# A change to a kernel

A Trainium2 kernel in raw Bass. Each change is traced through the code before it is run; then its result is given, and at the end why.

## The inputs

From the reference program:

~~~python
D_MODEL = 1024
BATCH = 1
SEQ = 512
DEPTH = 2
N_A_LAYERS = DEPTH // 2
N_B_LAYERS = DEPTH - N_A_LAYERS
PLE_DIM = 256
NORM_EPS = 1e-6
DN_HEADS = 8
DN_DK = 128
DN_DV = 128
DN_CONV = 4
DN_CHUNK = 64
DN_QK = DN_HEADS * DN_DK
DN_V = DN_HEADS * DN_DV
DN_IN = 2 * DN_QK + 2 * DN_V + 2 * DN_HEADS
DIL_CONFIGS = ((128, 1), (512, 4), (2048, 16))
N_ATT_GROUPS = len(DIL_CONFIGS)
HEAD_DIM = 128
Q_PER_GROUP = 4
KV_PER_GROUP = 2
Q_REP = Q_PER_GROUP // KV_PER_GROUP
ATT_BLOCK = 128
ALIBI_MAX = 8.0
Q_WIDTH = N_ATT_GROUPS * Q_PER_GROUP * HEAD_DIM
KV_WIDTH = N_ATT_GROUPS * 2 * KV_PER_GROUP * HEAD_DIM
ATT_OUT = Q_PER_GROUP * HEAD_DIM
MOE_GROUPS = 4
MOE_EXPERTS_PER_GROUP = 8
MOE_EXPERTS = MOE_GROUPS * MOE_EXPERTS_PER_GROUP
MOE_TOPK = 2
MOE_HIDDEN = 512
MOE_BLOCK = 128
kernel_name = 'yoco_deltanet_dilated_hmoe'
~~~

The reference program's inputs, by name, type and shape:

~~~text
x: float32 [1, 512, 1024]
p: float32 [2, 1, 512, 256]
a_norm: float32 [1, 1024]
a_w_in: float32 [1, 1024, 4112]
a_conv: float32 [1, 4, 3072]
a_A_log: float32 [1, 8]
a_dt_bias: float32 [1, 8]
a_o_norm: float32 [1, 128]
a_w_out: float32 [1, 1024, 1024]
kv_norm: float32 [1024]
w_kv: float32 [1024, 1536]
k_norm: float32 [3, 128]
b_norm: float32 [1, 1024]
b_w_q: float32 [1, 1024, 1536]
b_q_norm: float32 [1, 3, 128]
b_w_out: float32 [1, 512, 1024]
ffn_norm: float32 [2, 1024]
w_router_group: float32 [2, 1024, 4]
b_router_group: float32 [2, 4]
w_router_expert: float32 [2, 1024, 32]
b_router_expert: float32 [2, 32]
w1: float32 [2, 32, 1024, 512]
w3: float32 [2, 32, 1024, 512]
w2: float32 [2, 32, 512, 1024]
ple_norm: float32 [2, 1024]
w_ple_gate: float32 [2, 1024, 1024]
w_ple_proj: float32 [2, 256, 1024]
~~~

## The kernel

This version passes the check below. Parts that the changes do not touch are left out, as marked.

~~~python
from contextlib import ExitStack
import concourse.bass as bass
from concourse import mybir
import numpy as np
F32 = mybir.dt.float32
BF16 = mybir.dt.bfloat16
F32R = mybir.dt.float32r
I32 = mybir.dt.int32
ACT = mybir.ActivationFunctionType
ALU = mybir.AluOpType
AX = mybir.AxisListType
P = 128
D = 1024
SEQ = 512
NT = SEQ // P
DC = D // P
HALF = 512
EPS = 1e-6
PLE = 256
HEADS, DK = 8, 128
# ... lines 21 to 96 left out
def prefetch_experts(sp, k, layer, slots=range(RING)):
# ... lines 98 to 128 left out
def store_rows(sp, k, layer, tiles, settled):
    for t in tiles:
        sp.wait_ge(*settled[t])
        sp.dma_start(k.rows[layer][t * P:(t + 1) * P, :], k.H[:, t, :]).then_inc(k.s_rows, 16)
# ... lines 133 to 138 left out
def gate(k, layer, half):
# ... lines 140 to 146 left out
def norm_semaphores(k, tag):
    s = Net()
    (s.ss, s.var, s.std, s.rstd, s.turned, s.xnT, s.xnT_odd) = (
        k.sem(f"{tag}_{name}") for name in ("ss", "var", "std", "rstd", "turned", "xnT", "xnT_odd"))
# ... lines 151 to 155 left out
def norm_chunk(pe, s, c):
    pe.wait_ge(s.xnT_odd if c % 2 else s.xnT, c // 2 + 1)
def norm_scalar(act, k, s, gain, fresh=True, meanwhile=None, banks=DC):
# ... lines 159 to 162 left out
    for c in range(1, DC, 2):
        act.wait_ge(s.turned, c + 1)
        act.activation(k.xnT[:, c, :], k.bank[c % banks][:, :], ACT.Copy, scale=gain[:, c:c + 1]).then_inc(s.xnT_odd, 1)
def norm_scalar_rows(act, k, s, arrived=None, tiles=range(0, NT, 2)):
    for t in tiles:
        if arrived:
            act.wait_ge(*arrived[t])
        act.activation(k.xn[:, t, :], k.H[:, t, :], ACT.Square, accum_out=k.ss[:, t:t + 1]).then_inc(s.ss, 1)
    act.wait_ge(s.var, 1)
    act.activation(k.std[:, :], k.var[:, :], ACT.Sqrt).then_inc(s.std, 1)
    act.wait_ge(s.rstd, 1)
    for t in range(1, NT, 2):
        act.activation(k.xn[:, t, :], k.H[:, t, :], ACT.Copy, scale=k.rstd[:, t:t + 1]).then_inc(s.xn_odd, 1)
def load_sqrt_table(act, k):
    act.activation(k.scrap[:, :], k.eps, ACT.Sqrt)
def norm_vector(dve, k, s, gain, fresh=True, banks=DC):
    if fresh:
        norm_vector_rows(dve, k, s)
    for c in range(0, DC, 2):
        dve.wait_ge(s.turned, c + 1)
        dve.tensor_scalar(k.xnT[:, c, :], k.bank[c % banks][:, :], gain[:, c:c + 1], None,
                          ALU.mult).then_inc(s.xnT, 1)
def norm_vector_rows(dve, k, s, arrived=None, tiles=range(1, NT, 2)):
# ... lines 186 to 192 left out
    dve.tensor_scalar(k.var[:, :], k.ss[:, :], 1.0 / D, EPS, ALU.mult, ALU.add).then_inc(s.var, 1)
    dve.wait_ge(s.std, 1)
    dve.reciprocal(k.rstd[:, :], k.std[:, :]).then_inc(s.rstd, 1)
    dve.wait_ge(s.rstd, 1)
    for t in range(0, NT, 2):
        dve.tensor_scalar(k.xn[:, t, :], k.H[:, t, :], k.rstd[:, t:t + 1], None, ALU.mult).then_inc(s.xn, 1)
def squares_scalar(act, k, s, t, out):
    act.activation(out, k.H[:, t, :], ACT.Square, accum_out=k.ss[:, t:t + 1]).then_inc(s.ss, 1)
# ... lines 201 to 203 left out
def variance(dve, k, s, by_scalar, by_vector):
    dve.wait_ge(s.ss_odd, by_vector)
    dve.wait_ge(s.ss, by_scalar)
    dve.tensor_scalar(k.var[:, :], k.ss[:, :], 1.0 / D, EPS, ALU.mult, ALU.add).then_inc(s.var, 1)
# ... lines 208 to 210 left out
def inverse_deviation(dve, k, s):
    dve.wait_ge(s.std, 1)
    dve.reciprocal(k.rstd[:, :], k.std[:, :]).then_inc(s.rstd, 1)
def raw_chunk_scalar(act, k, s, c, gain, banks):
    act.wait_ge(s.turned, c + 1)
    act.activation(k.xnT[:, c, :], k.bank[c % banks][:, :], ACT.Copy, scale=gain[:, c:c + 1]).then_inc(s.xnT_odd, 1)
def raw_chunk_vector(dve, k, s, c, gain, banks):
    dve.wait_ge(s.turned, c + 1)
    dve.tensor_scalar(k.xnT[:, c, :], k.bank[c % banks][:, :], gain[:, c:c + 1], None, ALU.mult).then_inc(s.xnT, 1)
# ... lines 220 to 259 left out
def raw_chunk(act, k, g, n):
    act.wait_ge(g.turned, n + 1)
    c = TURNED[n]
    act.activation(undivided(k, c), k.bank[c][:, :], ACT.Copy, scale=k.g_a[:, c:c + 1]).then_inc(g.raw, 1)
def input_scalar(act, k, g):
    for t in range(0, NT, 2):
        act.wait_ge(*g.x[t])
        act.activation(input_squares(k, t), k.H[:, t, :], ACT.Square, accum_out=k.ss[:, t:t + 1]).then_inc(g.ss, 1)
# ... lines 268 to 274 left out
def input_vector(dve, k, g):
# ... lines 276 to 281 left out
    dve.tensor_scalar(k.var[:, :], k.ss[:, :], 1.0 / D, EPS, ALU.mult, ALU.add).then_inc(g.var, 1)
    dve.wait_ge(g.std, 1)
    dve.reciprocal(k.rstd[:, :], k.std[:, :]).then_inc(g.rstd, 1)
    dve.wait_ge(g.rstd, 1)
    dve.wait_ge(g.ident, 16)
    for t in range(NT):
        dve.tensor_scalar(diagonal(k)[:, t, :], k.ident, k.rstd[:, t:t + 1], None, ALU.mult).then_inc(g.diag, 1)
# ... lines 289 to 291 left out
    for c in range(DC):
        dve.wait_ge(g.raw, TURNED.index(c) + 1)
        dve.tensor_tensor(k.xnT[:, c, :], undivided(k, c), deviations_row(k), ALU.mult).then_inc(g.xnT, 1)
# ... lines 295 to 306 left out
        last = pe.matmul(k.bank[ROW_CHUNK][:, t * P:(t + 1) * P], k.ones, diagonal(k)[:, t, :], start=True, stop=True)
    last.then_inc(g.spread, 1)
def input_chunk(pe, g, c):
    pe.wait_ge(g.xnT, c + 1)
# ... lines 311 to 318 left out
        last = pe.matmul(k.bank[2 + j][part_of(j), :], k.w_ab[:, c, :], k.xnT[:, c, :], start=(c < PARTS),
                         stop=(c >= DC - PARTS), skip_group_check=True)
# ... lines 321 to 326 left out
        last = pe.matmul(k.bank[2][:, t * 2 * HEADS:(t + 1) * 2 * HEADS], k.by_gate[:, t * P:(t + 1) * P], k.folded[:, :],
                         start=True, stop=True)
    last.then_inc(g.ab, 1)
def gates_pool(pool, k, g):
# ... lines 331 to 333 left out
    for j in range(1, PARTS):
        if j > 1:
            pool.wait_ge(g.folds, j - 1)
        pool.tensor_tensor(k.folded[:, :], first, k.ident[:, part_of(j)], ALU.add).then_inc(g.folds, 1)
# ... lines 338 to 343 left out
def gates_scalar(act, k, g):
# ... lines 345 to 356 left out
    act.activation(k.beta[:, :, :], ab[:, :, 0:HEADS], ACT.Exp, scale=-1.0).then_inc(g.eb, 1)
    act.activation(k.sp[:, :, :], k.sp[:, :, :], ACT.Exp, scale=-1.0).then_inc(g.es, 1)
# ... lines 359 to 428 left out
def invert_blocks(pool, k, s, g):
    part = slice(64 * g, 64 * (g + 1))
    L = k.Lb[part, :].rearrange("p (i j) -> p i j", i=BLOCK)
    T = k.Tb[part, :].rearrange("p (i j) -> p i j", i=BLOCK)
# ... lines 433 to 436 left out
    for j in range(BLOCK - 1):
        below = BLOCK - 1 - j
        step = k.step[part, 0:below * (j + 1)].rearrange("p (i c) -> p i c", i=below)
# ... lines 440 to 447 left out
def delta(k, loads, following):
# ... lines 449 to 452 left out
    bank = k.bank
# ... lines 454 to 459 left out
    def joined(a, l, t=None):
        a = a[:, 0:NT * P // 2] if t is None else a[:, t * P // 2:(t + 1) * P // 2]
        return a.rearrange("p (n b) -> p n b", b=1 << l)
    low, high = slice(0, P // 2), slice(P // 2, P)
    sides = ((slice(0, P), slice(0, P)), (low, high))
    with nc_block(k) as block:
        @block.tensor
        def _(pe):
            def queries_keys(h):
# ... lines 469 to 471 left out
                for j in range(2):
                    if h:
                        pe.wait_ge(s.conv, 2 * h - 1 + j)
                    for c in range(DC):
                        m = pe.matmul(bank[j][:, :], w[:, c, j, :], k.xnT[:, c, :], start=(c == 0), stop=(c == DC - 1))
# ... lines 477 to 479 left out
            def first_queries():
                w = load_half_head(k, 0, 0)[0].rearrange("p (c j n) -> p c j n", c=DC, j=2)
                pe.wait_ge(g.first_half, 16)
                for n, c in enumerate(TURNED):
# ... lines 484 to 490 left out
            def first_keys():
                w = load_half_head(k, 0, 0)[0].rearrange("p (c j n) -> p c j n", c=DC, j=2)
                for c in range(DC):
                    m = pe.matmul(bank[1][:, :], w[:, c, 1, :], k.xnT[:, c, :], start=(c == 0), stop=(c == DC - 1))
# ... lines 495 to 497 left out
            def values_gates(h):
                pe.wait_ge(s.vz_landed[h % 2], 16 * (h // 2 + 1))
                w = load_half_head(k, h, 1)[0].rearrange("p (c j n) -> p c j n", c=DC, j=2)
                for j in range(2):
# ... lines 502 to 505 left out
                    for c in range(DC):
                        m = pe.matmul(bank[j][:, :], w[:, c, j, :], k.xnT[:, c, :], start=(c == 0), stop=(c == DC - 1))
# ... lines 508 to 510 left out
            def unit(u, chunks):
                n, t = u // NT, u % NT
                for c in chunks:
                    w = k.w_out_late[c] if n else R.flat(0)[:, c * HALF:(c + 1) * HALF]
# ... lines 515 to 668 left out
        def _(dve):
            def conv(x, out, at, arrived, stepped, finished, taps=range(CONV)):
                which, h = at
                tap = lambda n: k.conv_w[:, which, h * CONV + n:h * CONV + n + 1]
                for n in taps:
# ... lines 674 to 678 left out
                    ins = dve.scalar_tensor_tensor(out[:, n:], x[:, 0:SEQ - n], tap(CONV - 1 - n), out[:, n:],
                                                   ALU.mult, ALU.add)
# ... lines 681 to 756 left out
            def remainder(h, t):
                dve.wait_ge(s.tok, 2 * h + 2)
                dve.wait_ge(s.kS, 3 * h + t)
                dve.scalar_tensor_tensor(k.vb[:, t, :], tile(bank[2], t), head_of(k.beG, h)[:, t:t + 1], k.vb[:, t, :],
                                         ALU.mult, ALU.add).then_inc(s.r, 1)
            def recur(h):
# ... lines 763 to 783 left out
                for t in range(NT - 1):
# ... lines 785 to 788 left out
                    else:
                        dve.wait_ge(s.St, 3 * h + t)
                        dve.scalar_tensor_tensor(new, old, head_of(k.eGlast, h)[:, t:t + 1], tile(bank[4], t),
                                                 ALU.mult, ALU.add).then_inc(s.St, 1)
# ... lines 793 to 819 left out
            for u in range(2 * NT):
                dve.wait_ge(done, u + 1)
                out = k.H[:, u % NT, u // NT * HALF:(u // NT + 1) * HALF]
                dve.tensor_tensor(out, out, bank[OUT_BANKS[u]][:, :], ALU.add).then_inc(added, 1)
        @block.scalar
        def _(act):
# ... lines 826 to 846 left out
            def keys(h):
# ... lines 848 to 850 left out
                for j in range(2):
                    act.wait_ge(s.ln, 2 * h + j + 1)
                    act.activation(k.rnorm[:, j, :], k.rnorm[:, j, :], ACT.Exp, scale=-0.5).then_inc(s.rn, 1)
                act.wait_ge(s.clip, 2 * h + 1)
                act.activation(k.L[:, h, :, :], k.L[:, h, :, :], ACT.Exp, scale=-1.0).then_inc(s.dec, 1)
# ... lines 856 to 866 left out
            def root(h):
                act.wait_ge(s.oss, h + 1)
                act.activation(k.rnorm[:, 2, :], bank[2][:, :], ACT.Ln, bias=k.eps[:, 0:1],
                               scale=1.0 / DK).then_inc(s.ln_o, 1)
                act.wait_ge(s.ln_o, h + 1)
                act.activation(k.rnorm[:, 2, :], k.rnorm[:, 2, :], ACT.Exp, scale=-0.5).then_inc(s.rn_o, 1)
# ... lines 873 to 904 left out
        def _(sp):
# ... lines 906 to 918 left out
            def export(h):
                sp.wait_ge(s.L, h + 1)
                out = k.L_blocks[h // GROUP].rearrange("(r h t) (i j) -> h r i t j", r=per, h=GROUP, i=BLOCK)
                for r in range(per):
                    rows = slice(r * BLOCK, (r + 1) * BLOCK)
# ... lines 924 to 927 left out
            def scatter(group):
                sp.wait_ge(s.flipped, group + 1)
                for which, src in ((0, k.Tb), (1, k.Lb)):
                    for r in range(per):
                        rows = slice(r * BLOCK, (r + 1) * BLOCK)
                        out = k.inverses[which, GROUP * group:GROUP * (group + 1), :, rows, rows].rearrange(
                            "h t i j -> (h t) i j")
                        at = 64 * group + 16 * r
                        sp.dma_start(out, src[at:at + 16, :].rearrange("p (i j) -> p i j", i=BLOCK)).then_inc(s.returned, 16)
# ... lines 937 to 944 left out
            def w_out_first():
                sp.wait_ge(s.proj_qk, 2 * HEADS)
                sp.dma_start(R.flat(0).rearrange("p (h n) -> p h n", h=HEADS),
                             k.w_out[:, :, 0:HALF]).then_inc(R.landed[0], 16)
            def w_out_late(heads):
                for h in heads:
                    sp.dma_start(k.w_out_late[h], k.w_out[:, h, HALF:]).then_inc(s.w_late, 16)
# ... lines 952 to 980 left out
ROWS = P // 4
NSCORE = 4 * P
NEAR_STEPS = P + 3 * ROWS
# ... lines 984 to 989 left out
def key_semaphores(k, tag):
    s = feature_semaphores(k, tag)
    (s.ss, s.ss_odd, s.var, s.std, s.rstd, s.xn, s.xn_odd, s.turned, s.xnT, s.xnT_odd, s.vproj, s.v, s.xh, s.xh_odd, s.xq) = (
        k.sem(f"{tag}_{name}") for name in
        ("ss", "ss_odd", "var", "std", "rstd", "xn", "xn_odd", "turned", "xnT", "xnT_odd", "vproj", "v", "xh", "xh_odd",
# ... lines 995 to 1016 left out
def root_logarithm(act, k, s, n, bank):
# ... lines 1018 to 1020 left out
    act.activation(k.rnorm[:, n % 2, :], bank[:, :], ACT.Ln, bias=k.eps, scale=1.0 / HD).then_inc(s.ln, 1)
def root_power(act, k, s, n):
    act.wait_ge(s.ln, n + 1)
    act.activation(k.rnorm[:, n % 2, :], k.rnorm[:, n % 2, :], ACT.Exp, scale=-0.5).then_inc(s.rn, 1)
# ... lines 1025 to 1032 left out
        out, bank, rnorm = in_residues(out), residues(bank[:, :]), residues(rnorm)
    else:
        bank = bank[:, :]
    dve.scalar_tensor_tensor(out, bank, gain, rnorm, ALU.mult, ALU.mult).then_inc(s.out, 1)
class Keys:
# ... lines 1038 to 1044 left out
    def tensor(self, pe):
        k, s, bank = self.k, self.s, self.k.bank
# ... lines 1047 to 1051 left out
        def project(j, tokens):
            w = self.weights(j // KVPG)[:, :, j % KVPG * HD:(j % KVPG + 1) * HD]
            for c in range(DC):
                last = pe.matmul(bank[(j + 2) % 4][:, tokens], w[:, c, :], k.xnT[:, c, tokens], start=(c == 0), stop=(c == DC - 1))
# ... lines 1056 to 1058 left out
        for j in range(KVPG):
            project(j, slice(0, AHEAD * P))
# ... lines 1061 to 1068 left out
        pe.wait_ge(s.xnT, 1)
        pe.wait_ge(s.xnT_odd, 1)
        for j in range(KVPG):
            project(j, slice(AHEAD * P, SEQ)).then_inc(s.proj, 1)
        sums(0)
        for j in range(KVPG, self.heads):
# ... lines 1075 to 1078 left out
            project(j, slice(0, SEQ)).then_inc(s.proj, 1)
            sums(j - 1)
        w = k.ring[:, 3:3 + GROUPS, :].rearrange("p g (c n) -> p g c n", c=DC)[:, :, :, KVPG * HD:]
        for n, (strided, d) in enumerate(self.units()):
# ... lines 1083 to 1087 left out
            for c in range(DC):
                if strided:
                    last = pe.matmul(bank[6 + n % 2][:, :], k.xnT[:, c, d::4], w[:, 1:, c, :], start=(c == 0),
                                     stop=(c == DC - 1))
                else:
                    last = pe.matmul(bank[6 + n % 2][:, 0:KVPG * HD], k.xnT[:, c, d * P:(d + 1) * P], w[:, 0, c, :],
# ... lines 1094 to 1097 left out
    def scalar(self, act):
        k, s, bank = self.k, self.s, self.k.bank
        act.wait_ge(*k.left.summed)
        act.activation(k.xn_last[:, HALF:], k.H[:, AHEAD, HALF:], ACT.Square, accum_out=k.ss[:, 0:1]).then_inc(s.ss, 1)
        act.wait_ge(s.var, 1)
        act.activation(k.std[:, AHEAD:NT], k.var[:, AHEAD:NT], ACT.Sqrt).then_inc(s.std, 1)
        act.wait_ge(s.rstd, 1)
        act.activation(k.xn_last[:, 0:HALF], k.H[:, AHEAD, 0:HALF], ACT.Copy, scale=k.rstd[:, AHEAD:NT]).then_inc(s.xn_odd, 1)
        act.wait_ge(s.turned, 2)
        for c in range(4):
            last = act.activation(k.xnT[:, 4 + c, AHEAD * P:], bank[7][:, c * P:(c + 1) * P], ACT.Copy,
                                  scale=k.g_kv[:, 4 + c:5 + c])
# ... lines 1110 to 1119 left out
        for c in range(DC):
            act.activation(k.xhT[:, c, :], k.xhT[:, c, :], ACT.Copy, scale=k.g_b[:, c:c + 1]).then_inc(s.xq, 1)
    def vector(self, dve):
        k, s, bank = self.k, self.s, self.k.bank
        dve.wait_ge(s.ss, 1)
        dve.tensor_tensor(k.ss[:, AHEAD:NT], k.ss[:, AHEAD:NT], k.ss[:, 0:1], ALU.add).then_inc(s.ss_odd, 1)
        dve.wait_ge(s.ss_odd, 1)
        dve.tensor_scalar(k.var[:, AHEAD:NT], k.ss[:, AHEAD:NT], 1.0 / D, EPS, ALU.mult, ALU.add).then_inc(s.var, 1)
        dve.wait_ge(s.std, 1)
        dve.reciprocal(k.rstd[:, AHEAD:NT], k.std[:, AHEAD:NT]).then_inc(s.rstd, 1)
        dve.wait_ge(s.rstd, 1)
        dve.tensor_scalar(k.xn_last[:, HALF:], k.H[:, AHEAD, HALF:], k.rstd[:, AHEAD:NT], None, ALU.mult).then_inc(s.xn, 1)
        dve.wait_ge(s.turned, 1)
        low = bank[6][:, :].rearrange("p (c n) -> p c n", c=4)
        dve.tensor_tensor(k.xnT[:, 0:4, AHEAD * P:], low, bcast(k.g_kv[:, 0:4], 2, P), ALU.mult).then_inc(s.xnT, 1)
# ... lines 1135 to 1140 left out
        for n, (strided, d) in enumerate(self.units()):
# ... lines 1142 to 1149 left out
def attention(k, preceding, load_out, following, block, past):
# ... lines 1151 to 1153 left out
    bank, R = k.bank, k.R
# ... lines 1155 to 1175 left out
    def _(pe):
# ... lines 1177 to 1198 left out
        def output(out, u, chunks, first, last):
            t, n = place(u)
            w = k.w_out_b
            for c in chunks:
                ins = pe.matmul(out[:, :], k.aoT[:, c, t * P:(t + 1) * P], w[:, c, n * HALF:(n + 1) * HALF],
# ... lines 1204 to 1206 left out
        def scores(b):
# ... lines 1208 to 1214 left out
            for g in (1, 2):
                for d in range(4):
                    at = n * P + d * ROWS
                    last = pe.matmul(out[d * ROWS:(d + 1) * ROWS, (g + 1) * P:(g + 2) * P], k.qT[:, g * QPG + qh, at:at + ROWS],
# ... lines 1219 to 1227 left out
        def combine(b):
            qh, n = blocks[b]
            head = qh // 2
            mine = slice(head * HD, (head + 1) * HD)
# ... lines 1232 to 1239 left out
            if n == NT - 1:
                for g in (1, 2):
                    for d in range(4):
                        at = (g - 1) * P + d * ROWS
                        last = pe.matmul(bank[OUT][:, d * P:(d + 1) * P], k.V[:, g, d, mine], k.PTb[:, :, at:at + ROWS], start=False,
# ... lines 1245 to 1295 left out
    def _(dve):
        def scaled(n):
            dve.wait_ge(q.rn, n + 1)
            for t in range(NT):
                tile = slice(t * P, (t + 1) * P)
# ... lines 1301 to 1303 left out
        def biased(b):
# ... lines 1305 to 1309 left out
            dve.scalar_tensor_tensor(sc[:, lo:2 * P], k.dist[:, lo:2 * P], -slope(0, qh), scores[:, lo:2 * P],
                                     ALU.mult, ALU.add)
            for g in (1, 2):
                here = slice((g + 1) * P, (g + 2) * P)
                at = 2 * P + (g - 1) * NEAR_STEPS + (NT - 1 - n) * ROWS
                last = dve.scalar_tensor_tensor(sc[:, here], k.dist[:, at:at + P], -slope(g, qh), scores[:, here],
                                                ALU.mult, ALU.add)
# ... lines 1317 to 1328 left out
        def add(out_bank, u, times):
            t, n = place(u)
            out = k.H[:, t, n * HALF:(n + 1) * HALF]
# ... lines 1332 to 1334 left out
            dve.tensor_tensor(out, out, out_bank[:, :], ALU.add).then_inc(s.added, 1)
        def add_early(u):
            add(bank[early_bank_of(u)], u, u + 1)
# ... lines 1338 to 1360 left out
        for u in range(2 * NT):
            add(bank[FINAL[u]], u, EARLY_UNITS + u + 1)
# ... lines 1363 to 1412 left out
def route_semaphores(k, layer):
    s = norm_semaphores(k, f"rt{layer}")
    (s.logits, s.gdiff, s.gexp, s.ediff, s.eexp, s.chosen, s.ranks, s.most, s.steps, s.places,
     s.parts, s.extra, s.sums, s.cleared, s.both, s.even, s.odd, s.product, s.kept, s.found) = (
        k.sem(f"rt{layer}_{name}") for name in
        ("logits", "gdiff", "gexp", "ediff", "eexp", "chosen", "ranks", "most", "steps", "places",
         "parts", "extra", "sums", "cleared", "both", "even", "odd", "product", "kept",
# ... lines 1420 to 1424 left out
        last = pe.matmul(out[:, :], memory.inputs[:, c, t * P:(t + 1) * P], memory.weights[:, c, :],
                         start=(c == 0), stop=(c == 1))
# ... lines 1427 to 1432 left out
def early_second(pe, k, s, layer):
    pe.wait_ge(k.s_p, 16 * 3 * (layer + 1))
    for t in range(EARLY_SECOND):
        from_p(pe, k, k.early_second_p, k.bank[early_bank(t)], t).then_inc(s.product, 1)
def first_half(pe, k, s, tiles):
    for t in tiles:
        if t == NT - 1:
            pe.wait_ge(s.kept, 1)
        from_p(pe, k, k.early_p, k.bank[product_bank(t)], t).then_inc(s.product, 1)
def keep_half(act, k, s, tiles):
    for t in tiles:
        act.wait_ge(s.product, EARLY_SECOND + t + 1)
        act.activation(k.product[:, t, :], k.bank[product_bank(t)][:, :], ACT.Copy).then_inc(s.kept, 1)
def keep_second(act, k, s):
    act.wait_ge(s.parts, 1)
    for t in range(EARLY_SECOND):
        act.wait_ge(s.product, t + 1)
        act.activation(k.y[:, t * HALF:(t + 1) * HALF], k.bank[early_bank(t)][:, :], ACT.Copy).then_inc(s.kept, 1)
def route_tensor(pe, k, s, layer, settled):
# ... lines 1452 to 1455 left out
    for c in range(DC):
        norm_chunk(pe, s, c)
        last = pe.matmul(k.bank[c % 2][c % 2 * ODD:c % 2 * ODD + LOGITS, :], k.w_router[:, layer, c, :], k.xnT[:, c, :],
# ... lines 1459 to 1477 left out
        last = pe.matmul(out, k.ones_b, k.M[:, u, :], start=(u == 0), stop=(u == NT - 1))
# ... lines 1479 to 1503 left out
def route_vector(dve, k, s, layer, settled):
# ... lines 1505 to 1508 left out
    for t in range(1, NT, 2):
# ... lines 1510 to 1512 left out
        squares_vector(dve, k, s, t, k.product[:, 2:4, :].rearrange("p t n -> p (t n)"))
# ... lines 1514 to 1518 left out
    dve.wait_ge(s.rstd, 1)
# ... lines 1520 to 1522 left out
    odd = slice(ODD, ODD + LOGITS)
# ... lines 1524 to 1526 left out
    for t in range(NT):
        dve.wait_ge(s.logits, t + 1)
        logits = dve.scalar_tensor_tensor(lg[:, t, :], k.bank[2 + t][:, 0:LOGITS], k.rstd[:, t:t + 1],
                                          k.b_router[:, layer, :], ALU.mult, ALU.add)
# ... lines 1531 to 1539 left out
    ch.link(dve.tensor_tensor(
        el[:, :, :].rearrange("p t (g e) -> p t g e", g=MG),
        lg[:, :, MG:].rearrange("p t (g e) -> p t g e", g=MG),
        bcast(k.gq[:, :, :], 3, ME), ALU.add))
# ... lines 1544 to 1548 left out
        last = dve.max_index(k.best_at[:, t, :], k.best[:, t, :], el[:, t, :])
# ... lines 1550 to 1553 left out
    ch.link(dve.tensor_copy(k.at[:, :, :], k.best_at[:, :, 0:2]))
    experts = bcast(k.iota[:, 0:EXPERTS], 1, NT)
    dve.tensor_tensor(k.oh1[:, :, :], experts, bcast(k.at[:, :, 0], 2, EXPERTS), ALU.is_equal).then_inc(s.found, 1)
    ch.link(dve.tensor_tensor(k.oh2[:, :, :], experts, bcast(k.at[:, :, 1], 2, EXPERTS), ALU.is_equal))
    dve.wait_ge(s.found, NT)
    dve.tensor_tensor(k.ed[:, :], k.best[:, :, 1], k.best[:, :, 0], ALU.subtract).then_inc(s.ediff, 1)
    dve.tensor_tensor(k.M[:, :, :], k.oh1[:, :, :], k.oh2[:, :, :], ALU.add).then_inc(s.chosen, 1)
# ... lines 1561 to 1564 left out
    ch.link(dve.tensor_tensor(k.rank[:, :, :], k.rank[:, :, :], raw, ALU.add))
def split_deviations(dve, k, ch):
    parts = k.aux[:, :, :, RSTD:PARTED]
    ch.link(dve.tensor_copy(parts[:, :, :, 0], bcast(k.rstd[:, :], 2, PAIRS)))
    ch.link(dve.tensor_tensor(k.gs[:, :], k.rstd[:, :], parts[:, :, 0, 0], ALU.subtract))
    ch.link(dve.tensor_copy(parts[:, :, :, 1], bcast(k.gs[:, :], 2, PAIRS)))
    ch.link(dve.tensor_tensor(parts[:, :, :, 2], bcast(k.gs[:, :], 2, PAIRS), parts[:, :, :, 1], ALU.subtract))
def route_pool(pool, k, s, layer, settled):
# ... lines 1573 to 1576 left out
    pool.tensor_tensor(k.both[:, :], k.ident[:, 0:LOGITS], k.ident[:, ODD:ODD + LOGITS], ALU.add).then_inc(s.both, 1)
def weigh_tokens(dve, k, s):
    ch = s.chain
    dve.wait_ge(s.gexp, 1)
    ch.link(dve.tensor_reduce(k.gs[:, :], k.ge[:, :, :], AX.X, ALU.add))
    dve.wait_ge(s.eexp, 1)
    ch.link(dve.scalar_tensor_tensor(k.gs[:, :], k.e2[:, :], 1.0, k.gs[:, :], ALU.add, ALU.mult))
    ch.link(dve.reciprocal(k.c1[:, :], k.gs[:, :]))
    ch.link(dve.tensor_tensor(k.c1[:, :], k.c1[:, :], k.rstd[:, :], ALU.mult))
# ... lines 1586 to 1588 left out
    ch.link(dve.tensor_tensor(k.Wt[:, :, :], k.oh1[:, :, :], k.oh2[:, :, :], ALU.add))
# ... lines 1590 to 1630 left out
        last = pe.matmul(k.bank[bank][:, 0:2], k.slot1h[:, t, :],
                         k.aux[:, t, bass.ds(pair, 1), PLACE:WEIGHT].rearrange("p q s -> p (q s)"),
                         start=(t == 0), stop=(t == NT - 1))
# ... lines 1634 to 1636 left out
        last = pe.matmul(k.bank[5][:, 0:PARTED - WEIGHT], k.slot1h[:, t, :],
                         k.aux[:, t, bass.ds(pair, 1), WEIGHT:PARTED].rearrange("p q s -> p (q s)"),
                         start=(t == 0), stop=(t == NT - 1))
    last.then_inc(s.weighed, 1)
def place_slots(dve, k, s, pair, i, alone=False, bank=4):
    dve.wait_ge(s.ids, i + 1)
    held = k.held[:, bass.ds(pair, 1)]
    dve.tensor_reduce(held, k.bank[bank][:, 0:2], AX.X, ALU.add).then_inc(s.held, 1)
# ... lines 1645 to 1647 left out
    dve.tensor_scalar(k.index[:, :], held, float(ABSENT), None, ALU.add).then_inc(s.index, 1)
def weigh_slots(dve, k, s, pair, i):
    dve.wait_ge(s.weighed, i + 1)
    dve.tensor_reduce(k.slot_rstd[:, bass.ds(pair, 1)], k.bank[5][:, RSTD - WEIGHT:PARTED - WEIGHT], AX.X, ALU.add)
    for e in range(2):
        half = slice(e * SLOTS, (e + 1) * SLOTS)
        last = dve.tensor_reduce(k.slot_weight[half, bass.ds(pair, 1)], k.bank[5][half, 3 * e:3 * e + 3], AX.X, ALU.add)
# ... lines 1655 to 1671 left out
        last = pe.transpose(k.bank[4 + half][:, c * P:(c + 1) * P], k.xg[:, 4 * half + c::DC], k.ident)
# ... lines 1673 to 1683 left out
def parts_of(k, n):
    return [part[:, n * HALF:(n + 1) * HALF] for part in (k.high, k.low)]
# ... lines 1686 to 1693 left out
        last = dve.tensor_scalar(k.Sb[:, t * P:(t + 1) * P], k.iota, k.held[:, bass.ds(pair, 1)], float(ABSENT - t * P),
                                 ALU.subtract, ALU.is_equal)
# ... lines 1696 to 1702 left out
def add_results(dve, k, s, i, js):
    for j in js:
        n, t = j // NT, j % NT
        dve.wait_ge(s.spread, 8 * i + j + 1)
        out = k.H[:, t, n * HALF:(n + 1) * HALF]
        dve.tensor_tensor(out, out, k.bank[6 + j % 2][:, :], ALU.add).then_inc(s.added, 1)
# ... lines 1709 to 1715 left out
def add_last(dve, k, s, js):
    for j in js:
        n, t = j // NT, j % NT
        dve.wait_ge(s.spread, j + 1)
        out = k.H[:, t, n * HALF:(n + 1) * HALF]
        dve.tensor_tensor(out, out, k.bank[last_bank(j)][:, :], ALU.add).then_inc(s.added, 1)
def spread_last(pe, k, s, marked):
    pe.wait_ge(*marked)
    for j in range(2 * NT):
# ... lines 1725 to 1729 left out
        for q, part in enumerate(parts_of(k, n)):
            last = pe.matmul(k.bank[last_bank(j)][:, :], k.Sb[:, t * P:(t + 1) * P], part, start=(q == 0), stop=(q == 1))
        last.then_inc(s.spread, 1)
def spread(pe, k, s, i, js, alone=False):
    for j in js:
# ... lines 1735 to 1740 left out
        for m, part in enumerate(parts_of(k, n)):
            last = pe.matmul(k.bank[6 + j % 2][:, :], k.Sb[:, t * P:(t + 1) * P], part, start=(m == 0), stop=(m == 1))
        last.then_inc(s.spread, 1)
def expert_up(pe, k, m, half, memory, out, done, arrived, each=None, apart=None):
# ... lines 1745 to 1747 left out
    for c in range(DC // 2):
        at = half * DC // 2 + c
        for e in range(2):
            rows = w[:, c, e, :] if apart is None or c < DC // 2 - 1 else apart[:, e * HALF:(e + 1) * HALF]
            last = pe.matmul(out[e * SLOTS:(e + 1) * SLOTS, :], k.xT[:, at, e * SLOTS:(e + 1) * SLOTS], rows,
                             start=(at == 0), stop=(at == DC - 1))
# ... lines 1754 to 1759 left out
        last = pe.transpose(k.bank[0][:, c * P:(c + 1) * P], k.h[:, c::FC], k.ident)
# ... lines 1761 to 1775 left out
def down_product(pe, k, piece, c, n, apart=None):
    w = quarter(piece, c % 2 * 2 + n).rearrange("p (e n) -> p e n", e=2)
    if apart is not None:
        w = apart[:, :, n, :]
    for e in range(2):
        last = pe.matmul(k.bank[2 + n][e * SLOTS:(e + 1) * SLOTS, :], k.hT[:, c, e * SLOTS:(e + 1) * SLOTS], w[:, e, :],
                         start=(c == 0), stop=(c == FC - 1), skip_group_check=True)
    return last
LAST_ORDER = ((2, 0), (3, 0), (2, 1), (3, 1))
def last_pieces_arrived(pe, k, s, layer):
    landed = landed_counts(k, layer)
    for m in (4, 5):
# ... lines 1788 to 1790 left out
        for at in range(QUARTERS - 1):
            if m == 5:
                pe.wait_ge(s.last_landed[at], 16)
def expert_down_last(pe, k, s, last_s, layer):
# ... lines 1795 to 1806 left out
    for at, (c, n) in enumerate(LAST_ORDER):
        if at < QUARTERS - 1:
            pe.wait_ge(s.last_landed[at], 16)
        else:
            arrived(5)
        last = down_product(pe, k, slot_memory(k, 5), c, n)
        if c == FC - 1:
            last.then_inc(last_s.yps, 1)
def activate_hidden(act, k, s, i, pair, alone=False):
# ... lines 1816 to 1818 left out
    act.activation(k.h[:, :], k.bank[0][:, :], ACT.Silu, scale=k.slot_rstd[:, bass.ds(pair, 1)]).then_inc(s.silu, 1)
    act.wait_ge(s.hidden_turned, i + 1)
    act.activation(k.hT[:, :, :], k.bank[0][:, :].rearrange("p (c n) -> p c n", c=FC), ACT.Copy).then_inc(s.hT, 1)
def scale_results(act, k, s, i, alone=False):
# ... lines 1823 to 1826 left out
    for n in range(2):
        act.wait_ge(s.yps, 2 * i + n + 1)
        act.activation(parts_of(k, n)[0], k.bank[2 + n][:, :], ACT.Copy, scale=k.weight_now[:, 0:1]).then_inc(s.high, 1)
def scale_last(act, k, s, last):
# ... lines 1831 to 1833 left out
    for n in range(2):
        act.wait_ge(last.yps, n + 1)
        act.activation(parts_of(k, n)[0], k.bank[2 + n][:, :], ACT.Copy, scale=k.weight_now[:, 0:1]).then_inc(last.high, 1)
# ... lines 1837 to 1873 left out
        expert_up(pe, k, 1, 1, memory, k.bank[1], s.h3, arrived, apart=k.early_quarter if first else None)
# ... lines 1875 to 1893 left out
    identify_tokens(pe, k, s, 1, 1, bank=SECOND_IDS)
# ... lines 1895 to 1900 left out
    pair(turns, 0, last=True)
# ... lines 1902 to 1931 left out
    place_slots(dve, k, s, 1, 1, bank=SECOND_IDS)
# ... lines 1933 to 1944 left out
def experts_fetch(pool, k, s, r, layer):
    pool.wait_ge(k.s_rows, 16 * NT * (layer + 1))
    pool.wait_ge(r.product, EARLY_SECOND)
# ... lines 1948 to 1953 left out
def experts_loads(sp, k, s, r, layer):
# ... lines 1955 to 1965 left out
    def load_last(m, src):
        if m == PIECES - 1:
# ... lines 1968 to 1970 left out
            for at, (c, n) in enumerate(LAST_ORDER):
                which = c % 2 * 2 + n
                sp.dma_start(quarter(slot_memory(k, slot), which), quarter(src, which)).then_inc(
                    s.last_landed[at] if at < QUARTERS - 1 else landed[slot], 16)
    def load_of(j, q, pieces=range(PIECES)):
        def load(m, src):
# ... lines 1977 to 1980 left out
            if j is not None and n >= SLOTS_IN_RING:
                sem, count = ended(s, n - SLOTS_IN_RING)
                sp.wait_ge(sem, j * (TURN * (2 if sem is s.yps else 1)) + count)
            elif j is not None:
                sem, count = ended(s, TURN * PIECES + n - SLOTS_IN_RING)
                sp.wait_ge(sem, (j - 1) * (TURN * (2 if sem is s.yps else 1)) + count)
# ... lines 1987 to 1989 left out
            if j is None and n - SLOTS_IN_RING in SHARED:
# ... lines 1991 to 2061 left out
def embed_semaphores(k, layer):
    s = norm_semaphores(k, f"pe{layer}")
    (s.gate, s.sig, s.prod, s.sum, s.p, s.gates) = (
        k.sem(f"pe{layer}_{name}") for name in ("gate", "sig", "prod", "sum", "p", "gates"))
# ... lines 2066 to 2073 left out
def turn_ahead(pe, k, a, chunks):
# ... lines 2075 to 2077 left out
    for c in chunks:
        if c >= 4:
            pe.wait_ge(a.xnT_odd if c % 2 else a.xnT, c // 2 - 1)
# ... lines 2081 to 2083 left out
def ahead_scalar(act, k, s, a, j):
    t = j // 2
    if j % 2 and t < AHEAD:
        if t == AHEAD - 1:
            load_sqrt_table(act, k)
        act.wait_ge(s.sum, j + 1)
        act.activation(rows_ahead(k, t), k.H[:, t, :], ACT.Square, accum_out=k.ss[:, t:t + 1]).then_inc(a.ss, 1)
        if t == AHEAD - 1:
            act.wait_ge(a.var, 1)
            act.activation(k.std[:, 0:AHEAD], k.var[:, 0:AHEAD], ACT.Sqrt).then_inc(a.std, 1)
            act.wait_ge(a.rstd, 1)
            act.activation(rows_ahead(k, 1), k.H[:, 1, :], ACT.Copy, scale=k.rstd[:, 1:2]).then_inc(a.xn_odd, 1)
            act.activation(k.scrap[:, :], k.eps, ACT.Sigmoid)
    if j == 2 * AHEAD:
        act.wait_ge(s.sum, j + 1)
        act.activation(k.product[:, 0, :], k.H[:, AHEAD, 0:HALF], ACT.Square, accum_out=k.ss[:, AHEAD:NT]).then_inc(a.ss, 1)
        for c in range(1, DC, 2):
            act.wait_ge(a.turned, c + 1)
            act.activation(k.xhT[:, c, 0:AHEAD * P], k.bank[2 + c % 4][:, 0:AHEAD * P], ACT.Copy).then_inc(a.xnT_odd, 1)
            act.wait_ge(a.xnT_odd, c // 2 + 1)
            last = act.activation(k.xnT[:, c, 0:AHEAD * P], k.xhT[:, c, 0:AHEAD * P], ACT.Copy, scale=k.g_kv[:, c:c + 1])
        last.then_inc(a.keys, 1)
def ahead_vector(dve, k, s, a, j):
    if j == 2 * AHEAD - 1:
        dve.wait_ge(a.ss, AHEAD)
        dve.tensor_scalar(k.var[:, 0:AHEAD], k.ss[:, 0:AHEAD], 1.0 / D, EPS, ALU.mult, ALU.add).then_inc(a.var, 1)
        dve.wait_ge(a.std, 1)
        dve.reciprocal(k.rstd[:, 0:AHEAD], k.std[:, 0:AHEAD]).then_inc(a.rstd, 1)
        dve.wait_ge(a.rstd, 1)
        for t in range(0, AHEAD, 2):
            dve.tensor_scalar(rows_ahead(k, t), k.H[:, t, :], k.rstd[:, t:t + 1], None, ALU.mult).then_inc(a.xn, 1)
    if j == 2 * AHEAD:
        for c in range(0, DC, 2):
            dve.wait_ge(a.turned, c + 1)
            dve.tensor_copy(k.xhT[:, c, 0:AHEAD * P], k.bank[2 + c % 4][:, 0:AHEAD * P]).then_inc(a.xnT, 1)
# ... lines 2119 to 2124 stand in the diff
    for j in range(2 * NT):
        t, n = j // 2, j % 2
        if j == 0:
            pe.wait_ge(s.gates, 16)
            norm_chunk(pe, s, DC - 4)
        elif j == 1:
            R.arrived(pe, GATE)
# ... lines 2132 to 2137 stand in the diff
            if a and j == 2 * NT - 1 and c == DC // 2:
                turn_ahead(pe, k, a, range(DC // 2, DC))
            last = pe.matmul(k.bank[j % 2][:, :], k.xnT[:, c, t * P:(t + 1) * P], w[:, c, :],
                             start=(c == 0), stop=(c == DC - 1))
        last.then_inc(s.gate, 1)
        if a and j == 2 * AHEAD:
            turn_ahead(pe, k, a, range(DC // 2))
    R.taken(GATE, s.gate, 2 * NT)
def embed_scalar(act, k, s, a, layer):
    for c in range(1, DC, 2):
        raw_chunk_scalar(act, k, s, c, k.g_ple[:, layer, :], 4)
    act.wait_ge(s.rstd, 1)
    for j in range(2 * NT):
# ... lines 2151 to 2156 stand in the diff
            ahead_scalar(act, k, s, a, j)
    if layer == 0:
        load_sqrt_table(act, k)
def embed_vector(dve, k, s, r, a, layer):
    for c in range(0, DC, 2):
        raw_chunk_vector(dve, k, s, c, k.g_ple[:, layer, :], 4)
    dve.wait_ge(r.kept, NT + EARLY_SECOND)
    for j in range(2 * NT):
        t, n = j // 2, j % 2
# ... lines 2166 to 2171 stand in the diff
        dve.tensor_tensor(out, out, k.sg[:, j % 2, :], ALU.add).then_inc(s.sum, 1)
        if a:
            ahead_vector(dve, k, s, a, j)
def feed_forward(k, layer, following, block, before):
    r = route_semaphores(k, layer)
    s = expert_semaphores(k, f"mx{layer}")
    m = more_semaphores(k, layer)
    last = last_semaphores(k, layer)
    R = k.R
    e = embed_semaphores(k, layer)
    a = norm_semaphores(k, "ahead") if layer == 0 else None
    if a:
        row_semaphores(k, a, "ahead")
        a.keys = k.sem("ahead_keys")
    s.frees = (s.half0, s.h1, s.half2, s.h3, s.half4, s.yps)
    settled = [(last.added, NT + t + 1) for t in range(NT)]
    by_scalar, by_vector = (0, 1, 2), (3,)
    @block.tensor
    def _(pe):
        route_tensor(pe, k, r, layer, before)
# ... lines 2192 to 2239 left out
        route_pool(pool, k, r, layer, before)
        experts_fetch(pool, k, s, r, layer)
        more_experts(pool, k, m, r, layer, lambda n, i, pair: fetch_rows(pool, k, s, layer, i, alone=True))
    @block.sync
    def _(sp):
        def more(slot, src):
            sp.dma_start(slot_memory(k, slot), src).then_inc(m.landed, 16)
        experts_loads(sp, k, s, r, layer)
        sp.wait_ge(*ended(s, PAIRS * PIECES - 7))
        for dst, src in embedded(k, layer):
            sp.dma_start(dst, src).then_inc(e.p, 16)
        sp.wait_ge(*ended(s, PAIRS * PIECES - 8))
        sp.dma_start(*gate(k, layer, 0)).then_inc(e.gates, 16)
        sp.wait_ge(*ended(s, (PAIRS - 1) * PIECES + GATE))
        sp.dma_start(*gate(k, layer, 1)).then_inc(k.R.landed[GATE], 16)
        def load_more(n, i, pair):
            sp.wait_ge(s.yps, 2 * i)
            load_expert_pair(k, layer, pair, more)
        more_experts(sp, k, m, r, layer, load_more,
                     first=lambda: sp.wait_ge(*s.gate_landed),
                     then=lambda: sp.dma_start(*gate(k, layer, 1)).then_inc(m.reloaded, 16))
# ... lines 2261 to 2270 stand in the diff
        k.left.gated, k.left.keys = (e.gate, 2 * NT), (a.keys, 2)
def nc_block(k):
    return k.nc.Block()
def host_distances():
    row = np.arange(P)
    d, j = row // ROWS, row % ROWS
    back = P + (4 * j + d)[:, None] - np.arange(2 * P)[None, :]
    parts = [np.where((back >= 0) & (back <= WINDOW), back, BIG)]
    steps = j[:, None] + (P - ROWS) - np.arange(NEAR_STEPS)[None, :]
    for every in (1, 4):
        parts.append(np.where((steps >= 0) & (steps % every == 0), 4.0 * steps, BIG))
    return np.concatenate(parts, axis=1).astype(np.float32)
CONSTS = (("ident", P), ("ones", P), ("iota", P), ("first", EXPERTS), ("eps", 1), ("place", 2 * NT))
TRIANGLES = (("before", P), ("upto", P))
def host_constants():
    i = np.arange(P)
    t = {
        "ident": np.eye(P),
        "ones": np.ones((P, P)),
        "before": (i[:, None] < i[None, :]),
# ... lines 2291 to 2303 left out
def build(nc, t, out):
    with ExitStack() as ctx:
# ... lines 2306 to 2317 left out
        k.bank = [ctx.enter_context(nc.psum_tensor(f"bank{i}", [P, HALF], F32)) for i in range(8)]
        k.w1, k.w3, k.w2, k.w_heads, k.p_t = (t[name] for name in ("w1", "w3", "w2", "w_heads", "p_t"))
        k.w_gate, k.w_proj = t["w_ple_gate"], t["w_ple_proj"]
        k.out_t = out[0].rearrange("(t p) d -> p t d", p=P)
        k.ring = sb("ring", [P, RING, 4096])
        k.H = sb("H", [P, NT, D])
# ... lines 2324 to 2327 left out
        k.late_p.weights, k.late_p.inputs = (
            k.ring3[:, 1, at:at + 1024].rearrange("p (c n) -> p c n", c=2) for at in (0, 1024))
        k.xnT = k.ring2[:, 0, :].rearrange("p (c n) -> p c n", c=DC)
        k.xn = k.ring2[:, 1, :].rearrange("p (t d) -> p t d", t=NT)
        k.xhT = k.ring2[:, 1, :].rearrange("p (c n) -> p c n", c=DC)
        k.rows = [nc.dram_tensor(f"rows{layer}", (SEQ, D), F32, kind="Internal").ap() for layer in range(2)]
        k.consts = sb("consts", [P, sum(n for _, n in CONSTS)])
# ... lines 2335 to 2348 left out
        (k.ss, k.var, k.std, k.rstd) = (
            sb(name, [P, NT]) for name in
            ("ss", "var", "std", "rstd"))
# ... lines 2352 to 2354 left out
        k.s_out = k.sem("stored")
# ... lines 2356 to 2370 left out
        with phase():
# ... lines 2372 to 2383 left out
            k.y = sb("y", [P, D])
# ... lines 2385 to 2389 left out
            k.best, k.at = (best[:, at:at + NT * n].rearrange("p (t n) -> p t n", t=NT) for at, n in ((0, 8), (64, 2)))
            k.best_at = sb("best_at", [P, NT, 8], mybir.dt.uint32)
            k.lg, k.gd, k.gq, k.ge = (
                k.y[:, at:at + NT * n].rearrange("p (t e) -> p t e", t=NT)
                for at, n in ((HALF, MG + EXPERTS), (HALF + 256, MG), (HALF + 320, MG), (HALF + 384, MG)))
            k.product = sb("product", [P, NT, HALF])
            k.by_expert, k.both = k.product[:, 0, :], k.product[:, 1, 0:LOGITS]
            sb("below", [P, 64])
            k.xg = sb("xg", [P, D])
            k.sg = sb("sg", [P, 2, HALF])
            k.h, k.hT = k.sg[:, 0, :], k.sg[:, 1, :].rearrange("p (c n) -> p c n", c=FC)
            k.xT = sb("xT", [P, DC, 2 * SLOTS])
            with phase():
                k.early_quarter = sb("early_quarter", [P, 2 * HALF])
                k.early_piece = sb("early_piece", [P, 2, 2, HALF])
            k.Sb, _ = sb("Sb", [P, SEQ], F32R), sb("between", [P, SEQ])
            k.high, k.low = (sb(name, [P, D], F32R) for name in ("high", "low"))
# ... lines 2407 to 2410 left out
            k.early_p.weights = k.sg[:, :, :]
        with phase():
            spare = sb("spare", [P, 2 * HALF])
# ... lines 2414 to 2446 left out
            def loads(sp, g, weights):
                x = t["x"][0].rearrange("(t p) d -> p t d", p=P)
                for n in range(NT):
                    sp.dma_start(k.H[:, n, :], x[:, n, :]).then_inc(*g.x[n])
# ... lines 2451 to 2472 left out
            (k.T, k.V) = (shared[:, at:at + 1024].rearrange("p (b t n) -> p b t n", b=2, t=NT) for at in (5632, 6656))
            k.zeros = k.T[:, 0, :, :].rearrange("p t n -> p (t n)")
            k.w_out_late = ([spare[:, n * HALF:(n + 1) * HALF] for n in range(2)]
                            + [a[:, n * HALF:(n + 1) * HALF] for a in (k.Lb, k.Tb) for n in range(2)]
# ... lines 2477 to 2480 left out
            part = lambda at, n: by_head[:, at * SEQ:(at + n) * SEQ]
            four = lambda a: a.rearrange("p (t n) -> p t n", t=NT)
            k.qk = part(0, 4).rearrange("p (b j n) -> p b j n", b=2, j=2)
            k.sqr = part(4, 2).rearrange("p (j n) -> p j n", j=2)
            k.cv = by_head[:, 6 * SEQ:9 * SEQ].rearrange("p (j n) -> p j n", j=3)
            k.dif, k.glogB = (four(part(at, 1)) for at in (9, 10))
            k.eGrow = k.rnorm[:, 2, :]
            k.C = part(4, 2).rearrange("p (l t n) -> p l t n", l=JOINS, t=NT)
            k.kd, k.vb, k.us = (four(part(at, 1)) for at in (10, 1, 2))
            k.X = part(0, 1)[:, 0:NT * P // 2]
            k.osq, k.og = (part(at, 1) for at in (6, 7))
# ... lines 2492 to 2509 left out
        def group(w, slot, g):
            return (k.R.flat(slot).rearrange("p (c n) -> p c n", c=DC),
                    w.rearrange("(p c) n -> p c n", c=DC)[:, :, g * HALF:(g + 1) * HALF])
# ... lines 2513 to 2568 left out
def kernel(**inputs):
# ... lines 2570 to 2576 left out
    for name in ("w1", "w3", "w2"):
        by_quarter = data[name].reshape(2, PAIRS, 2, P, 2, QUARTERS, HALF)
# ... lines 2579 to 2586 left out
    for what in ("w", "b"):
        data[f"{what}_router"] = _np.concatenate(
            [_np.asarray(inputs[f"{what}_router_{part}"]) for part in ("group", "expert")], axis=-1)
# ... lines 2590 to 2598 left out
    out = nc.dram_tensor("out_0", (1, SEQ, D), F32, kind="ExternalOutput").ap()
# ... lines 2600 to 2602 left out
~~~

## The check

Each version is built for the chip and then run in the instruction-level simulator with its race detector on. The run must end, and the outputs must be finite and agree with the reference within bounds. A version can fail by a data race, a semaphore race, a deadlock, NaN or inf, wrong values, a read of memory that it has not written, or a refusal by the build. The simulator fills memory that was never written with NaN and refuses most reads of bytes that still belong to an earlier tile. The race detector takes semaphore waits and drains, with what follows from them, as order. Queue order serves between TensorE's matmuls and transposes, except in the row-tile case below; on another engine it does not order a compute instruction's write after an earlier compute instruction's read, whatever the distance. It also counts as data races, when nothing orders them, two engines on one PSUM bank and 32-partition quadrant, reads included; two matmuls from different row tiles of one tiling mode into one bank and quadrant; and two Pool instructions in which different Q7 cores both read or both write the same 16 partitions, the cores being counted from each operand's start partition. A wait on an engine's compute instruction covers its earlier compute instructions. Most reads of SBUF or PSUM bytes last written under another tensor's name are refused, padding included.

## Change 1, to the kernel above

~~~diff
--- before.py
+++ after.py
@@ -2119,6 +2119,8 @@
             dve.wait_ge(a.xnT, c // 2 + 1)
             last = dve.tensor_scalar(k.xnT[:, c, 0:AHEAD * P], k.xhT[:, c, 0:AHEAD * P], k.g_kv[:, c:c + 1], None, ALU.mult)
         last.then_inc(a.keys, 1)
+def final_columns(part):
+    return slice(part * HALF // 2, (part + 1) * HALF // 2)
 def embed_tensor(pe, k, s, a):
     R = k.R
     turn_residual(pe, k, s, 4)
@@ -2132,6 +2134,14 @@
         else:
             pe.wait_ge(s.prod, j - 1)
         w = (k.ring3[:, 0, :], R.flat(GATE))[n].rearrange("p (c n) -> p c n", c=DC)
+        if a is None and j == 2 * NT - 1:
+            for part in range(2):
+                at = final_columns(part)
+                for c in range(DC):
+                    last = pe.matmul(k.bank[2 - part][:, at], k.xnT[:, c, t * P:(t + 1) * P], w[:, c, at],
+                                     start=(c == 0), stop=(c == DC - 1))
+                last.then_inc(s.gate, 1)
+            break
         for c in range(DC):
             if j == 0:
                 norm_chunk(pe, s, c)
@@ -2151,6 +2161,12 @@
         act.wait_ge(s.gate, j + 1)
         if j >= 2:
             act.wait_ge(s.sum, j - 1)
+        if a is None and j == 2 * NT - 1:
+            for part in range(2):
+                act.wait_ge(s.gate, j + 1 + part)
+                act.activation(k.sg[:, 1, final_columns(part)], k.bank[2 - part][:, final_columns(part)], ACT.Sigmoid,
+                               scale=k.rstd[:, NT - 1:NT]).then_inc(s.sig, 1)
+            break
         act.activation(k.sg[:, j % 2, :], k.bank[j % 2][:, :], ACT.Sigmoid,
                        scale=k.rstd[:, j // 2:j // 2 + 1]).then_inc(s.sig, 1)
         if a:
@@ -2166,6 +2182,15 @@
         dve.wait_ge(s.sig, j + 1)
         early = k.y[:, t * HALF:(t + 1) * HALF] if t < EARLY_SECOND else None
         product = k.product[:, t, :] if n == 0 else k.bank[4 + t][:, :] if early is None else early
+        if a is None and j == 2 * NT - 1:
+            for part in range(2):
+                at = final_columns(part)
+                dve.wait_ge(s.sig, j + 1 + part)
+                dve.tensor_tensor(k.sg[:, 1, at], k.sg[:, 1, at], product[:, at], ALU.mult).then_inc(s.prod, 1)
+                dve.wait_ge(s.prod, j + 1 + part)
+                out = k.H[:, t, HALF + part * HALF // 2:HALF + (part + 1) * HALF // 2]
+                dve.tensor_tensor(out, out, k.sg[:, 1, at], ALU.add).then_inc(s.sum, 1)
+            break
         dve.tensor_tensor(k.sg[:, j % 2, :], k.sg[:, j % 2, :], product, ALU.mult).then_inc(s.prod, 1)
         dve.wait_ge(s.prod, j + 1)
         out = k.H[:, t, n * HALF:(n + 1) * HALF]
@@ -2261,10 +2286,13 @@
         if following:
             following(sp)
         else:
-            for t in range(NT):
+            for t in range(NT - 1):
                 sp.wait_ge(e.sum, 2 * (t + 1))
                 sp.dma_start(k.out_t[:, t, :], k.H[:, t, :]).then_inc(k.s_out, 16)
-            sp.wait_ge(k.s_out, 16 * NT)
+            for n, at in enumerate((slice(0, HALF), slice(HALF, HALF + HALF // 2), slice(HALF + HALF // 2, D))):
+                sp.wait_ge(e.sum, 2 * (NT - 1) + n + 1)
+                sp.dma_start(k.out_t[:, NT - 1, at], k.H[:, NT - 1, at]).then_inc(k.s_out, 16)
+            sp.wait_ge(k.s_out, 16 * (NT - 1) + 16 * 3)
     if layer == 0:
         k.left = Net()
         k.left.summed, k.left.active = (e.sum, 2 * NT), (e.sig, 2 * NT)
~~~

### Trace

1. The diff, hunk by hunk.
- `final_columns(part)` is new: 0:256 for part 0, 256:512 for part 1.
- `embed_tensor`: when `a is None` and j = 7, two matmul groups go to `k.bank[2 - part]` (bank 2 columns 0:256, then bank 1 columns 256:512). Each increments `s.gate`, then the loop breaks.
- `embed_scalar`: j = 7 becomes two Sigmoids into `k.sg[:, 1, at]`, each incrementing `s.sig`.
- `embed_vector`: j = 7 becomes two multiply/add pairs on `k.sg[:, 1, at]` and on halves of `k.H[:, 3, 512:1024]`, with `s.prod` and `s.sum`.
- `feed_forward` final store: tiles 0 to 2 as before, tile 3 in three DMAs, and a new total on `k.s_out`.

2. Which layer takes the branch? `a = norm_semaphores(k, "ahead") if layer == 0 else None`, so only layer 1 does. The `if a` blocks skipped by the breaks are dead there. With NT = 4 the loop runs j = 0..7, so j = 7 is the last trip and each `break` skips nothing further. After it, `R.taken(GATE, s.gate, 2 * NT)` and `if layer == 0` still execute.

3. PE counts. First trip j = 0: gate becomes 1. Middle trip j = 4: gate becomes 5 after waiting `s.prod` >= 3. For j = 7 the line `pe.wait_ge(s.prod, j - 1)` stands ahead of the new block and waits for 6, meaning the multiplies of j = 0..5. Part 0 takes gate to 8 and part 1 to 9.

4. Does the part 1 write to bank 1 meet a reader? Bank 1 was last filled at j = 5 and read by the Sigmoid with sig 6. The multiply for j = 5 waits for sig 6 and then makes prod 6, which PE awaited. The read of bank 1 is over, and this closes.

5. Does bank 2 still have a reader or live contents? `turn_residual(pe, k, s, 4)` turns chunks into banks c % 4, so bank 2 held chunks 2 and 6. Both are even, read by DVE in `raw_chunk_vector`, which increments `xnT` to 2 and 4. At j = 0 the loop runs `norm_chunk(pe, s, c)` for every c; c = 6 waits `s.xnT` >= 4. So every DVE read of bank 2 precedes j = 0's last matmul and the new write. Earlier uses of bank 2 (down products, early products) lie before the turning overwrote it; their ordering against the turning is unchanged.

6. Could a second-half projection live in bank 2 at this point? DVE takes `k.product[:, t, :]`, `k.y`, or `k.bank[4 + t]`. The PSUM choices are banks 4 to 7 only. Layer 0's `turn_ahead` output in `bank[2 + c % 4]` belongs to the other layer. Nothing in bank 2 is wanted later, so a clear of its accumulation bits harms no one.

7. Accumulation. Each part is one group of eight matmuls, `start=(c == 0)`, `stop=(c == DC - 1)`, in its own bank. The Trainium skill's PSUM page says a first matmul clears the bits of the whole bank; with the two halves in separate banks neither clears the other's. ACT reads exactly the columns each group wrote, so no stale column is read.

8. Bank conflict while parts overlap. After gate 8, ACT reads bank 2 while PE writes bank 1. DVE reads the product of t = 3, which is bank 7 if t is not among the early ones. Also ACT may still read bank 0 for j = 6 while PE writes bank 2. All are different banks. Had part 1 stayed in part 0's bank, the same PSUM page would call that a collision; here it closes.

9. Operands. `w` views 4096 values as 8 by 512, so `w[:, c, at]` is 256 moving columns, matching the 256 output columns. The stationary operand is unchanged. Multiplication uses SBUF `sg` and at most one PSUM input, which is legal. `product[:, at]` slices a 512-wide view. `scale=k.rstd[:, NT - 1:NT]` is column 3, equal to j // 2.

10. ACT at j = 7: gate 8, then `s.sum` >= 6, so the add of j = 5, last reader of `sg[:, 1]`, is done. Part 0 writes columns 0:256, sig 8. Part 1 waits gate 9, writes 256:512, sig 9. DVE is then possibly using columns 0:256, disjoint bytes.

11. DVE at j = 7: sig 8, multiply, prod 8, wait prod 8, add into `H[:, 3, 512:768]`, sum 8. Then sig 9, multiply, prod 9, wait prod 9, add into `H[:, 3, 768:1024]`, sum 9. Each read after a write has its wait. `s.prod` and `s.sum` each have one incrementing engine in order, so no wait can be met by a different increment.

12. Does the extra gate value break the weight slot? `R.taken` records gate 8 while part 1 still reads `R.flat(GATE)` until gate 9. A load into that slot after the second layer would overwrite live weights. That layer has no `following`, and the printed sync queue does only stores after this. The reloads for `more_experts` come earlier in the queue and do not use this later record. It closes.

13. The store. t = 0, 1, 2 wait sum 2, 4, 6. Then n = 0 waits 7: j = 6 added columns 0:512. n = 1 waits 8: columns 512:768. n = 2 waits 9: columns 768:1024. While the first piece is read by DMA, DVE writes other columns. The pieces cover the row once. Increments are 3 + 3 = 6 DMAs, 96 in all; the final wait is 48 + 48 = 96, reachable and only complete at all six. The Trainium skill's DMA page warns that intermediate totals prove nothing about one DMA; this wait takes the full total.

14. Deadlock check: PE part 1 waits on nothing new; ACT waits on PE, DVE on ACT, SP on DVE. No cycle appears.

15. Weighing: no fault was met. The riskiest new access is the write to bank 2, closed by `norm_chunk` on chunk 6 at j = 0; next is the rewrite of bank 1, closed by `pe.wait_ge(s.prod, j - 1)`. The forecast is that the version passes.

Verdict before the run: it passes the check (chance of passing: 93 in 100).

### Result

The version passed the check.

## Why change 1 passed

A near version failed with a data race:

~~~text
PsumBankConflict: PSUM bank conflict (core 0): Activation READ(bank1) and the earlier PE WRITE(bank1) both use PSUM bank 1, partitions 0-31, and nothing orders them: the earlier instruction is PE instruction #4510 and engine Activation is only synchronized with PE instructions through #4502.
Prior Instruction I-9929 :  PE Matmult out=[dt.float32@bank1_set+256:[[512, 128], [1, 256]]] in=[dt.float32@ring_1_set+3840:[[24576, 128], [1, 256]], dt.float32@ring2_3_set+3968:[[8192, 128], [1, 128]]] start_tensor_calc=False stop_tensor_calc=True tile_size=(128, 128) tile_position=(0, 0)  update:S[pe1_gate]++1
[cut]
~~~

From that version to this one:

~~~diff
--- before.py
+++ after.py
@@ -2139,5 +2139,5 @@
                 at = final_columns(part)
                 for c in range(DC):
-                    last = pe.matmul(k.bank[1][:, at], k.xnT[:, c, t * P:(t + 1) * P], w[:, c, at],
+                    last = pe.matmul(k.bank[2 - part][:, at], k.xnT[:, c, t * P:(t + 1) * P], w[:, c, at],
                                      start=(c == 0), stop=(c == DC - 1))
                 last.then_inc(s.gate, 1)
@@ -2165,5 +2165,5 @@
             for part in range(2):
                 act.wait_ge(s.gate, j + 1 + part)
-                act.activation(k.sg[:, 1, final_columns(part)], k.bank[1][:, final_columns(part)], ACT.Sigmoid,
+                act.activation(k.sg[:, 1, final_columns(part)], k.bank[2 - part][:, final_columns(part)], ACT.Sigmoid,
                                scale=k.rstd[:, NT - 1:NT]).then_inc(s.sig, 1)
             break
~~~

The easiest place to break is layer 1's last gate product, j = 7, where one bank's work is split into two column halves that ACT consumes one at a time. After part 0, PE raises `s.gate` to 8 and at once starts part 1, while ACT, released by `act.wait_ge(s.gate, j + 1 + part)` with value 8, reads part 0's columns. `k.bank[2 - part]` keeps them apart: part 0 in bank 2, part 1 in bank 1.

The near version had `k.bank[1][:, at]` for both parts, in the matmul and in the Sigmoid. Its message names exactly that pair: an Activation read of bank 1 against a PE write at `bank1_set+256`, 256 columns wide, which is part 1. ACT was synchronised with PE only through #4502 and the write was #4510, eight matmuls later. Disjoint columns do not help, because the rule, in the message and in the Trainium skill's PSUM page, goes by bank and 32-partition quadrant.

The new use of bank 2 holds because `norm_chunk` at j = 0 waits for `s.xnT` to reach 4, which covers DVE's read of chunk 6. Bank 1 is free for part 1 because `pe.wait_ge(s.prod, j - 1)` waits for 6, which follows the Sigmoid of j = 5.

On a chip. No chip run of this version is shown, and a pass in the simulator leaves that open.

The trace in hindsight. Step 8 decided it: PE writes bank 1 while ACT reads bank 2, and sharing one bank would collide; the near version's message confirms that. Steps 4 and 5 close the reuse of both banks.

Step 3 is false in "j = 4: gate becomes 5 after waiting `s.prod` >= 3" only if the wait differs for that trip; the printed `pe.wait_ge(s.prod, j - 1)` gives 3, so it stands. 

Step 5's turning order (bank c % 4) and its "Earlier uses of bank 2" rested partly on the left-out body of `turn_residual`, and step 12 on left-out `R.taken`; the pass settles both for the simulator. The run also settles the count of 96 on `k.s_out`.

To carry over. When a PSUM result is split so that one engine reads the first part while TensorE still writes the second, check that the parts lie in different banks (or quadrants), since disjoint columns of one bank still conflict, and that the newly used bank's last reader is awaited.
